# A change to a kernel

A Trainium2 kernel in raw Bass. Each change is traced through the code before it is run; then its result is given, and at the end why.

## The inputs

From the reference program:

~~~python
D_MODEL = 1024
BATCH = 1
SEQ = 512
DEPTH = 2
N_EVEN = (DEPTH + 1) // 2
N_ODD = DEPTH // 2
NSA_HEADS = 8
HEAD_DIM = 64
KV_GROUPS = 2
HEADS_PER_GROUP = NSA_HEADS // KV_GROUPS
N_BRANCH = 3
CMP_BLOCK = 32
CMP_STRIDE = 16
CMP_HIDDEN = 128
SEL_BLOCK = 64
SEL_TOPK = 8
WINDOW = 512
Q_BLOCK = 128
FORCE_BONUS = 1e4
NEG = -1e30
POOL_WIDTH = D_MODEL // 2
POOL_WINDOWS = (2, 4, 8, 16)
POOL_GROUPS = len(POOL_WINDOWS)
POOL_GROUP_DIM = POOL_WIDTH // POOL_GROUPS
NSA_WIDTH = NSA_HEADS * HEAD_DIM
KV_WIDTH = KV_GROUPS * HEAD_DIM
GATE_WIDTH = NSA_HEADS * N_BRANCH
IN_WIDTH = NSA_WIDTH + N_BRANCH * 2 * KV_WIDTH + GATE_WIDTH + POOL_WIDTH
MIX_WIDTH = NSA_WIDTH + POOL_WIDTH
CONV_WIDTH = 31
FFN_HIDDEN = -(-8 * D_MODEL // (3 * 256)) * 256
DEPTH_2 = 1
GLA_HEADS = 4
GLA_DK = 64
GLA_DV = 128
GLA_QK_DIM = GLA_HEADS * GLA_DK
GLA_V_DIM = GLA_HEADS * GLA_DV
GATE_RANK = 16
GATE_NORMALIZER = 16.0
CHUNK = 64
CONV_DIM = 512
CONV_WIDTH_2 = 3
IN_DIM = sum(IN_SPLITS)
def setup_inputs(seed=0):
    out = dict(first_inputs(seed))
    for name, value in second_inputs(seed + 1).items():
        if name != "x":
            out[name + "_2"] = value
    return out
def setup_inputs(seed=0):
    import zlib
    import numpy as np
    out = dict(_drawn_inputs(seed))
    spreads = {}
    factors = {'cmp_pos_k': 8.0,
     'conv_b_pw1': 3.768,
     'conv_ln_b': 4.489,
     'conv_b_pw2': 2.701,
     'b_gate_2': 3.8,
     'gn_g_2': 3.755,
     'ln3_g_2': 27.76}
    for name, (base, spread) in spreads.items():
        noise = np.random.default_rng([zlib.crc32(name.encode()), seed]).standard_normal(out[name].shape)
        drawn = base * np.exp(spread * noise) if base else spread * noise
        out[name] = __import__('jax').numpy.asarray(drawn.astype(out[name].dtype))
    for name, factor in factors.items():
        out[name] = (out[name] * factor).astype(out[name].dtype)
    return out
~~~

## The kernel

This version passes the check below. Parts that the changes do not touch are left out, as marked.

~~~python
from contextlib import ExitStack
import concourse.bass as bass
from concourse import mybir
F32 = mybir.dt.float32
F32R = mybir.dt.float32r
ALU = mybir.AluOpType
ACT = mybir.ActivationFunctionType
AXX = mybir.AxisListType.X
P = 128
S = 512
TB = S // P
D = 1024
KD = D // P
SLOT = 2048
NH, GR, HPG, DH = 8, 2, 4, 64
NCMP = 31
# ... lines 17 to 24 left out
STRIP = 32
NS = P // STRIP
OWN = 3
# ... lines 28 to 32 left out
PHASES = [
    ("kvc", 1, 2), ("q", 2, 2), ("ck", 1, 1), ("ua", 1, 2), ("cv", 1, 1), ("gate", 1, 1), ("ub", 1, 2),
    ("kvs", 1, 2), ("kvw", 1, 2), ("pool", 1, 4), ("mix", 4, 2),
    ("up1", KF, 2), ("dn1", 16, 0.5), ("pw1", 8, 2), ("pw2", 4, 2), ("up2", KF, 2), ("dn2", 16, 0.5),
# ... lines 37 to 39 left out
N0, T0, F0 = {}, {}, {}
# ... lines 41 to 65 left out
MIX, FFN1, CONVIN, LN, FFN2, FINAL, GLAIN, FFN3, PLE, OUT = range(10)
OFF = {3: 0, 2: 512, 0: 896, 1: 1024}
BOTH = P + CONV * KD
class Chain:
    def __init__(self, eng, sem):
        self.eng, self.sem, self.base, self.j = eng, sem, 0, 0
    def link(self, ins, behind=0):
        ins.then_inc(self.sem, 1)
        self.j += 1
        self.eng.wait_ge(self.sem, self.base + (self.j - behind))
    def loop(self, i, per, first=0):
        self.before = self.base + self.j
# ... lines 78 to 81 left out
def petaps(m):
    return PELAST if m == KD - 1 else PETAPS
def program(nc, t):
    ctx = ExitStack()
    with ctx:
# ... lines 87 to 89 left out
        def sem(name):
            if name not in sems:
                sems[name] = ctx.enter_context(nc.semaphore(name))
            return sems[name]
# ... lines 94 to 103 left out
        ident = sb("ident", [P, P])
# ... lines 105 to 111 left out
        tok_rstd = wtap[:, 1, 0:TB]
        spare = wtap[:, 1, CONV - 1:CONV]
        tok_first, tok_sum = wtap[:, 1, TB:2 * TB], wtap[:, 1, 2 * TB:3 * TB]
# ... lines 115 to 145 left out
        wgate = t2[:, 1, 0:KD * STRIP].rearrange("p (k c) -> p k c", c=STRIP)
# ... lines 147 to 153 left out
        z, zc, mean, zsum, z4, diag, z0_hi, minus = region([
            ("z", [P, 2, CPAD + S], F32), ("zc", [P, KD, S], F32), ("mean", [P, S], F32), ("zsum", [P, S], F32),
            ("z4", [P, 2, NS, S + PELAST - NS], F32), ("diag", [P, 2, NS * (PELAST // NS), STRIP], F32),
# ... lines 157 to 170 left out
        state = qkd[:, :, :].rearrange("p c (n v) -> p c n v", v=GDV)
        pf_hi, pf_lo = region([("pf_hi", [P, 2, S], F32R), ("pf_lo", [P, 2, S], F32R)])
        ps = [ctx.enter_context(nc.psum_tensor(f"ps{i}", [P, S], F32)) for i in range(8)]
        silu = ps[4], ps[6]
        raw_full = [sem("raw_full0"), sem("raw_full1")]
        hi_done, split_done = sem("hi_done"), sem("split_done")
        panel_done, tile_done, bank_free = sem("panel_done"), sem("tile_done"), sem("bank_free")
# ... lines 178 to 183 stand in the diff
                if not (isinstance(n, int) and n < 2):
                    sp.wait_ge(split_done, n - 1)
                for dst, src in halves:
                    sp.dma_start(dst, src).then_inc(raw_full[slot], 16)
            def slot8(s):
                return raw[:, s].rearrange("p (k j c) -> p k j c", k=KD, j=2)
            def cols256(w, c0, s):
# ... lines 191 to 201 left out
            def looped(name, count, halves):
                with sp.Fori(0, count // 2) as i:
# ... lines 204 to 207 left out
            first_w = cols256(w, bass.ds(512, 256), 0)
            sp.dma_start(par[:, 0:P], t["par"][:, 0:P]).then_inc(sem("gains_in"), 16)
            for half in range(2):
                sp.dma_start(*first_w[half]).then_inc(sem(f"w{half}_in"), 16)
                for c in (2 * half, 2 * half + 1):
                    sp.dma_start(x[:, 2 * c:2 * c + 2, :], t["x"][:, 2 * c:2 * c + 2, :]).then_inc(sem(f"x{c}_in"), 16)
            load(1, 1, cols256(w, bass.ds(0, 256), 1))
            sp.dma_start(par[:, P:], t["par"][:, P:]).then_inc(sem("par_in"), 16)
            sp.dma_start(ident[:, :], t["ident"]).then_inc(sem("ident_in"), 16)
            load(2, 0, cols256(w, bass.ds(256, 256), 0))
# ... lines 218 to 222 left out
            straight("ua", 1, lambda i, s: cols256(w, bass.ds(1304, 256), s))
            compress_w("cv")
            straight("gate", 1, lambda i, s: [
                (raw[:, s, 0:KD * STRIP].rearrange("p (k c) -> p k c", c=STRIP)[:, a:a + 4],
                 w.rearrange("(k p) n -> p k n", p=P)[:, a:a + 4, 1280:1280 + STRIP]) for a in (0, 4)])
            straight("ub", 1, lambda i, s: cols256(w, bass.ds(1560, 256), s))
            for j, name in enumerate(("kvs", "kvw")):
                straight(name, 1, lambda i, s: cols256(w, bass.ds(768 + 256 * j, 256), s))
# ... lines 231 to 233 left out
            looped("mix", 4, lambda i, s: cols256(t["mix_w_out"][0], bass.ds(i * 256, 256), s))
            def ffn(up, dn, wg, wu, wd, off):
                looped(up, KF, lambda i, s: pair2(wg, bass.ds(i * 128, 128), wu, bass.ds(off + i * 128, 128), s))
# ... lines 237 to 239 left out
                with sp.Fori(0, KD) as m:
                    for h in range(2):
                        s = (n + h) % 2
                        load(2 * m + n + h, s, [
                            (r[s][:, 0:6, :], wdv[:, h, 0:6, bass.ds(m * P, P)]),
                            (r[s][:, 6:KHALF, :], wdv[:, h, 6:KHALF, bass.ds(m * P, P)])])
            def pair2(wa, c0, wb, c1, s):
                r = slot8(s)
                return [(r[:, :, 0, :], wa.rearrange("(k p) n -> p k n", p=P)[:, :, c0]),
                        (r[:, :, 1, :], wb.rearrange("(k p) n -> p k n", p=P)[:, :, c1])]
            ffn("up1", "dn1", t["ffn_w_gate"][0], t["ffn_w_up"][0], t["ffn_w_down"][0], 0)
            w = t["conv_w_pw1"][0]
            def stack(m):
# ... lines 253 to 262 stand in the diff
                if m >= 2:
# ... lines 264 to 269 stand in the diff
            ffn("up2", "dn2", t["ffn_w_gate"][1], t["ffn_w_up"][1], t["ffn_w_down"][1], 0)
            w2 = t["w_in_2"][0]
            straight("glr", 1, lambda i, s: [
                (slot8(s)[:, a:a + 4, 0, 0:16], w2.rearrange("(k p) n -> p k n", p=P)[:, a:a + 4, 1536:1552])
                for a in (0, 4)])
            straight("qk2", 2, lambda i, s: cols256(w2, bass.ds(256 * i, 256), s))
            straight("v2", 2, lambda i, s: cols256(w2, bass.ds(512 + 256 * i, 256), s))
            straight("cb2", 2, lambda i, s: cols256(w2, bass.ds(1552 + 256 * i, 256), s))
            looped("ccx", 4, lambda i, s: pair(w2, bass.ds(i * 128 + 2064, 128), bass.ds(i * 128 + 2576, 128), s))
            straight("g2", 2, lambda i, s: cols256(w2, bass.ds(1024 + 256 * i, 256), s))
            looped("mix2", 4, lambda i, s: cols256(t["w_out_2"][0], bass.ds(i * 256, 256), s))
            ffn("up3", "dn3", t["w_gate_upffn_2"][0], t["w_gate_upffn_2"][0], t["w_down_2"][0], FH)
            def ple(i, s):
                r = raw[:, s, 0:1280].rearrange("p (k c) -> p k c", c=P)
                return [(r[:, 0:8], t["w_ple_gate_2"][0].rearrange("(k p) n -> p k n", p=P)[:, :, bass.ds(i * P, P)]),
                        (r[:, 8:10], t["w_ple_proj_2"][0].rearrange("(k p) n -> p k n", p=P)[:, :, bass.ds(i * P, P)])]
            looped("ple", 8, ple)
            for k in range(KD):
                sp.wait_ge(sem("y_ready"), k + 1)
                sp.dma_start(t["out"][:, k, :], x[:, k, :]).then_inc(sem("y_out"), 16)
            sp.wait_ge(sem("y_out"), 16 * KD)
        @block.gpsimd
        def _(pool):
# ... lines 293 to 297 left out
            for dst, src in ((w2c[:, 0], t["cmp_k_w2"][0]), (w2c[:, 1], t["cmp_v_w2"][0]), (cbias[:, :, :], t["cbias"]),
                             (cvalid[:, :, :], t["cvalid"]), (dist[:, :], t["dist"]), (slopes[:, :], t["slopes"]),
                             (pinv[:, :], t["pinv"])):
                pool.dma_start(dst, src).then_inc(sem("att_consts"), 16)
# ... lines 302 to 304 left out
            def biases_of(r):
                if r >= 2:
                    pool.wait_ge(sem("s_taken"), 3 * (2 * r - 2))
                for g in range(GR):
                    c = r + g * HPG
                    ins = pool.tensor_tensor(biases[r % 2][g], dist[:, :], slopes[:, c:c + 1].broadcast_to([P, S]),
# ... lines 311 to 314 left out
            for gi in range(4):
                pool.wait_ge(bank_free, T0["ua" if gi < 2 else "ub"] + gi % 2 + 5)
                src, lo, w = up[:, gi], 0, 2 << gi
                for lev in range(gi + 1):
# ... lines 319 to 321 left out
                    own.link(pool.tensor_tensor(dst[:, lo:], src[:, lo:], src[:, lo - step:PPAD + S - step], ALU.add))
                    src = dst
                pool.tensor_scalar(src[:, PPAD + w:], src[:, PPAD + w:], 1.0 / w, None, ALU.mult)
                own.link(pool.tensor_tensor(src[:, PPAD:PPAD + w], src[:, PPAD:PPAD + w], pinv[:, 0:w], ALU.mult))
                pool.tensor_tensor(up[:, gi, PPAD:], src[:, PPAD:], up[:, gi, PPAD:], ALU.subtract)\
# ... lines 327 to 330 left out
            pool.wait_ge(panel_done, N0["pw1"])
            pool.wait_ge(sem("par_in"), 16)
            pool.memset(zsum[:, :], 0.0).then_inc(sem("zsum_ready"), 1)
            def add_channels(i, m):
                if m:
                    pool.wait_ge(sem("zc_ready"), m + 3)
                pool.wait_ge(sem("zsum_ready"), i + 1)
                pool.tensor_tensor(zsum[:, :].unsqueeze(1), zsum[:, :].unsqueeze(1), zc[:, m:m + 1, :], ALU.add)\
                    .then_inc(sem("zsum_ready"), 1)
                pool.wait_ge(sem("sq_ready"), 8 * LN + i + 1)
                pool.wait_ge(sem("sq_added"), 8 * LN + i)
                pool.tensor_tensor(sqacc[:, :], sqacc[:, :], sq[:, i % 2], ALU.add).then_inc(sem("sq_added"), 1)
            def diagonals(m):
                j = m % 2
                n = N0["pw1"] + m + 1
                pool.wait_ge(hi_done, n + 1)
                pool.wait_ge(split_done, n)
                pool.tensor_tensor(wlo[:, n % 2], raw[:, n % 2], whi[:, n % 2].bitcast(F32), ALU.subtract)\
                    .then_inc(split_done, 1)
                pool.wait_ge(sem("conv_done"), m + 1)
                eye = par[:, COL["strip_eye"]:COL["strip_eye"] + STRIP].unsqueeze(1)
                parts = [(0, NS * PETAPS // NS, COL["strip_taps"] + m * PETAPS)]
                if m == KD - 1:
                    parts.append((PETAPS, PELAST - PETAPS, COL["strip_last"]))
                for first, count, c in parts:
                    ins = pool.tensor_tensor(diag[:, j, first:first + count], eye.broadcast_to([P, count, STRIP]),
                                             par[:, c:c + count].unsqueeze(2).broadcast_to([P, count, STRIP]), ALU.mult)
                ins.then_inc(sem("diag_ready"), 1)
                if m == KD - 1:
                    pool.wait_ge(sem("ln_act"), 1 + 1)
# ... lines 361 to 369 stand in the diff
            for k in range(OWN, KD):
                pool.tensor_tensor(zc[:, k:k + 1, :], zc[:, k:k + 1, :], mean[:, :].unsqueeze(1), ALU.subtract)\
                    .then_inc(sem("ln_pool"), 1)
            pool.wait_ge(bank_free, T0["qk2"] + 4)
            pool.dma_start(wgu[:, :], t["w_gate_up_2"][0]).then_inc(sem("gla_consts"), 16)
            pool.dma_start(glm[:, :, :], t["glm"]).then_inc(sem("gla_consts"), 16)
            pool.memset(scan1[:, :], 1.0).then_inc(sem("gla_set"), 1)
# ... lines 377 to 380 left out
            def distance(lev):
# ... lines 382 to 387 left out
                ends = b3[:, :, last:last + 1].broadcast_to([P, 2 * S // (2 * m), 2 * m])
                pool.tensor_tensor(d3, *((b3, ends) if lev < len(LEVELS) else (ends, b3)), ALU.subtract)\
                    .then_inc(sem("dd_ready"), 1)
                pool.wait_ge(sem("dd_ready"), lev + 1)
            def short_conv(k):
                pool.wait_ge(sem("ccx_ready"), k + 1)
                for tap in range(3):
                    col = COL["conv_w_2"] + tap * 4 + k
                    own.link(pool.tensor_tensor(t3[:, min(tap, 1)], ccx[:, k % 2, tap:tap + S],
                                                par[:, col:col + 1].broadcast_to([P, S]), ALU.mult))
                    if tap:
                        own.link(pool.tensor_tensor(t3[:, 0], t3[:, 0], t3[:, 1], ALU.add))
# ... lines 400 to 412 left out
        def _(act):
            seq = Chain(act, sem("act_seq"))
            def hi(n, i=0, cols=SLOT):
# ... lines 416 to 418 left out
                act.activation(whi[:, n % 2, 0:cols], raw[:, n % 2, 0:cols], ACT.Copy).then_inc(hi_done, 1)
            def square(q, k, src, kk=None):
                if q or k >= 2:
                    act.wait_ge(sem("sq_added"), k + (8 * q - 1))
                act.activation(sq[:, (k if kk is None else kk) % 2], src, ACT.Square).then_inc(sem("sq_ready"), 1)
            def cast(dst, src, name, scale=1.0):
                act.activation(dst, src, ACT.Copy, scale=scale).then_inc(sem(name), 1)
            def gain(q, k):
                return par[:, bass.ds(NORMS[q] + k, 1)]
            def root(q):
                act.wait_ge(sem("sumsq"), q + (0 if q > LN else 1))
                act.activation(rstd[:, :], ps[4][:, :], ACT.Sqrt, bias=(eps5 if q == LN else eps6)[:, :],
                               scale=1.0 / D).then_inc(sem("std_ready"), 1)
            def root_tokens(q):
                act.wait_ge(sem("sumsq"), q + (0 if q > LN else 1))
                act.activation(tok_rstd, ps[4][:, 0:TB], ACT.Sqrt, bias=(eps5 if q == LN else eps6)[:, :],
                               scale=1.0 / D).then_inc(sem("std_ready"), 1)
            act.wait_ge(sem("consts_set"), 1)
            act.activation(wtap[:, 0, 0:1], eps5[:, :], ACT.Copy)
            act.wait_ge(sem("gains_in"), 16)
            for half in range(2):
                act.wait_ge(sem(f"w{half}_in"), 16)
                a = slice(half * SLOT // 2, (half + 1) * SLOT // 2)
                act.activation(whi[:, 0, a], raw[:, 0, a], ACT.Copy).then_inc(hi_done if half else sem("w0_hi"), 1)
# ... lines 443 to 447 left out
            for k in range(KD):
                square(MIX, k, x[:, k])
# ... lines 450 to 486 left out
            act.activation(acc[:, 1], ps[5][:, :], ACT.Copy).then_inc(sem("cmp_act"), 1)
            keys(1, "kvw")
            act.wait_ge(sem("cmp_pe"), 8)
            act.activation(acc[:, 3], ps[7][:, :], ACT.Copy).then_inc(sem("cmp_act"), 1)
# ... lines 491 to 497 left out
            def copy_pt(p, g):
# ... lines 499 to 502 left out
                act.activation(pts[g][:, 0:512], ps[4][:, :], ACT.Copy).then_inc(sem("pt_a"), 1)
                act.wait_ge(sem("pt_ready"), 3 * u + 3)
                act.activation(pts[g][:, 1024:1280], ps[6][:, 0:256], ACT.Copy).then_inc(sem("pt_a"), 1)
# ... lines 506 to 525 left out
            def late(q, name, use, ahead=0):
                for i in range(4):
                    if i >= ahead:
                        hi(N0[name] + i + 1)
                    for k in (2 * i, 2 * i + 1):
# ... lines 531 to 538 left out
                        square(q, k, x[:, k])
            late(FFN1, "mix", 0)
            def ffn(f, q, up_, dn, qn):
                hi(N0[up_] + 1)
                root(q)
                def hidden(i, j, more):
# ... lines 545 to 547 left out
                    cast(hid_hi[:, bass.ds(2 * i + j, 1), :], t1[:, j], "hidden_hi")
# ... lines 549 to 555 left out
                with act.Fori(0, 2) as i:
                    for j in range(4):
# ... lines 558 to 560 left out
                        xk = x[:, bass.ds(4 * i + j, 1), :]
                        if qn == FINAL:
# ... lines 563 to 566 left out
                            cast(act_hi[:, bass.ds(4 * i + j, 1), :], xk, f"xhi{GLAIN}",
                                 par[:, bass.ds(4 * i + (BOTH + j), 1)])
                        else:
                            square(qn, 4 * i + j, xk, j)
                            cast(act_hi[:, bass.ds(4 * i + j, 1), :], xk, f"xhi{qn}", gain(qn, 4 * i + j))
            ffn(0, FFN1, "up1", "dn1", CONVIN)
            hi(N0["pw1"] + 1)
            root(CONVIN)
            for m in range(KD):
                if m:
                    hi(N0["pw1"] + m + 1)
                b = COL["conv_b_pw1"] + 8 + m
# ... lines 579 to 604 stand in the diff
                    act.wait_ge(sem("zlo"), k - 1)
                seq.link(act.activation(silu[k % 2][:, :], t1[:, k % 2], ACT.Silu,
                                        scale=par[:, COL["conv_ln_g"] + k:COL["conv_ln_g"] + k + 1],
                                        bias=par[:, COL["conv_ln_b"] + k:COL["conv_ln_b"] + k + 1]))
                cast(act_hi[:, k], silu[k % 2][:, :], "zhi")
            late(FFN2, "pw2", 1, 1)
            ffn(1, FFN2, "up2", "dn2", FINAL)
            hi(N0["glr"] + 1)
            act.wait_ge(sem("sumsq"), FINAL)
            act.activation(tok_first, ps[4][:, 0:TB], ACT.Sqrt, bias=eps6[:, :], scale=1.0 / D)\
                .then_inc(sem("std_ready"), 1)
            act.wait_ge(sem("second_sum"), 1)
            act.activation(tok_rstd, tok_sum, ACT.Sqrt, bias=eps6[:, :], scale=1.0 / D).then_inc(sem("std_ready"), 1)
            def decay(lev):
# ... lines 619 to 621 left out
                seq.link(act.activation(ex[:, :], dd[:, :], ACT.Abs))
# ... lines 623 to 626 left out
            seq.link(act.activation(la2[:, :], la[:, :], ACT.Abs))
            seq.link(act.activation(la2[:, :], la2[:, :], ACT.Exp, scale=-1.0))
# ... lines 629 to 672 left out
            def ple(i, j, more):
# ... lines 674 to 678 left out
                square(OUT, 2 * i + j, x[:, bass.ds(2 * i + j, 1), :], j)
# ... lines 680 to 686 left out
        def _(pe):
# ... lines 688 to 691 left out
            def slot(n, k, width=256, c0=0):
                a = slice(k * width + c0, k * width + c0 + P)
# ... lines 694 to 696 left out
            def tile(T, i4, lhs, rhs, ks, sig, start=True, stop=True, act_wait=None, last=True):
                if start:
                    pe.wait_ge(bank_free, i4 + (T + 1))
                for k in ks:
                    if act_wait:
                        pe.wait_ge(*(act_wait(k) if callable(act_wait) else (sem(act_wait), k + 1)))
                    ins = mm3(bank(T)[:, :], lhs(k), rhs(k), start and k == ks[0], stop and k == ks[-1])
                if last:
                    ins.then_inc(sig, 1)
            def panel2(name, j, i=0, lhs=None, act_wait=None, after=None, ks=range(KD)):
                n, T = N0[name] + j, T0[name] + 2 * j
                pe.wait_ge(split_done, 2 * i + (n + 1))
                for c in range(2):
                    f = lhs(n, c) if lhs else (lambda k: slot(n, k, 256, c * P))
                    tile(T + c, 4 * i, f, act_k, ks, panel_done if c else tile_done,
                         act_wait=act_wait if c == 0 else None)
                    if c == 0 and after:
                        after()
            def first_panel(name, act_wait, mid=None):
# ... lines 716 to 718 left out
                for k in range(KD):
# ... lines 720 to 722 left out
                    for c in range(2):
                        ins = mm3(bank(T + c)[:, :], slot(n, k, 256, c * P), act_k(k), k == 0, k == KD - 1)
                        if k == KD - 1:
                            ins.then_inc(panel_done if c else tile_done, 1)
            def last_panel(name):
# ... lines 728 to 731 left out
                for k in range(KD):
                    mm3(bank(T + 1)[:, :], slot(n, k, 256, P), act_k(k), k == 0, k == KD - 1)\
# ... lines 734 to 742 left out
            def repeat_rstd(count, src=tok_rstd, dst=5):
                pe.wait_ge(sem("tok_inv"), count)
                for b in range(TB):
                    ins = pe.matmul(ps[dst][:, b * P:(b + 1) * P], src[:, b:b + 1].broadcast_to([P, P]),
                                    ident[:, :], start=True, stop=True)
# ... lines 748 to 759 left out
            panel2("q", 1)
            def compress(j, name):
# ... lines 762 to 765 left out
                for k in range(16):
                    w_hi, w_lo = slot(n, k, P)
                    pe.matmul(bank(T)[:, 0:124], w_hi, cmp[:, k].rearrange("p j n -> p (j n)"), start=k == 0, stop=False)
                    ins = pe.matmul(bank(T)[:, 0:62], w_lo, cmp[:, k, 0], start=False, stop=k == 15)
# ... lines 770 to 799 left out
            def compressed_transposes():
                pe.wait_ge(sem("cmp_dve"), 4)
                for g in range(GR):
                    for b in range(TB):
                        ins = pe.transpose(ps[4 + g][:, b * P:(b + 1) * P],
                                           s_sb[:, 0, b * 256 + g * P:b * 256 + (g + 1) * P], ident[:, :])
# ... lines 806 to 811 left out
            def values(br, name, out):
                pe.wait_ge(bank_free, T0[name] + 6)
                for kb in range(TB):
                    ins = pe.transpose(out[:, kb * P:(kb + 1) * P], vf[:, br, kb * P:(kb + 1) * P], ident[:, :])
                ins.then_inc(sem("vT_ready"), 1)
            compress(0, "ck")
            panel2("ua", 0, after=compressed_keys)
# ... lines 819 to 823 left out
            for k in range(KD):
                g = k % NS
                ins = pe.matmul(bank(T)[g * STRIP:(g + 1) * STRIP, :], wgate[:, k], x[:, k], start=k < NS,
                                stop=k >= KD - NS)
            ins.then_inc(panel_done, 1)
            panel2("ub", 0, after=gates_and_compressed_values)
            panel2("kvs", 0, after=compressed_transposes)
# ... lines 831 to 833 left out
            panel2("kvw", 0, after=lambda: values(0, "kvs", ps[6]))
# ... lines 835 to 859 left out
            def transposed(p, g):
                u = 2 * p + g
                pe.wait_ge(sem("p_ready"), u + 1)
                for kbs, bk, name, count in (((0,), 4, "pt_a", 2 * u - 1), ((1, 3), 5, "pt_v", u), ((2,), 6, "pt_a", 2 * u)):
# ... lines 864 to 866 left out
                    for kb in kbs:
                        for qb in range(kb, TB):
                            ins = pe.transpose(ps[bk][:, c:c + P], probs(p, g, qb)[:, kb * P:(kb + 1) * P], ident[:, :])
# ... lines 870 to 914 left out
            for k in range(4):
                for b in range(TB):
                    ins = pe.transpose(ps[4 + k][:, b * P:(b + 1) * P], acc[:, b, k * P:(k + 1) * P], ident[:, :])
                ins.then_inc(sem("oT_ready"), 1)
            panel2("mix", 0, ks=[4, 5, 6, 7, 0, 1, 2, 3],
                   act_wait=lambda k: (sem("y_lo"), k - 3) if k >= 4 else (sem("o_lo"), k + 1))
            panel2("mix", 1)
            panel2("mix", 0, 1)
            last_panel("mix")
            def ffn(f, q, up_, dn):
                first_panel(up_, f"act{q}", lambda: sumsq(q))
                panel2(up_, 1)
                with pe.Fori(1, KF // 2) as i:
                    for j in range(2):
                        panel2(up_, j, i)
# ... lines 930 to 940 left out
            first_panel("pw1", f"act{CONVIN}", lambda: sumsq(CONVIN))
            panel2("pw1", 1)
            def convolve(m):
                j = m % 2
                pe.wait_ge(sem("diag_ready"), m + 1)
                pe.wait_ge(sem(f"z_stacked{j}"), 16 * NS * (m // 2 + 1))
                pe.wait_ge(sem("zc_ready"), m + 1)
                if m:
                    pe.wait_ge(sem("ln_act"), 1)
                    pe.matmul(ps[5 + j][:, :], minus[:, :], z0_hi[:, :], start=True, stop=False)
                groups = petaps(m) // NS
                for q in range(groups):
                    for i in range(NS):
# ... lines 954 to 967 stand in the diff
                                    start=start and b == 0, stop=not start, skip_group_check=True)
                return ins
            offsets = bank(T0["pw1"] + 13)
            pe.wait_ge(sem("zsum_ready"), KD)
            add_tokens(offsets, zsum, True)
            pe.wait_ge(sem("sq_added"), 8 * LN + 7)
            add_tokens(ps[5], sqacc, True)
            pe.wait_ge(sem("zc_ready"), KD + 2)
            add_tokens(offsets, zc[:, KD - 1]).then_inc(sem("ln_pe"), 1)
# ... lines 977 to 988 stand in the diff
            last_panel("pw2")
            ffn(1, FFN2, "up2", "dn2")
            n = N0["glr"]
            pe.wait_ge(split_done, n + 1)
            tile(T0["glr"], 0, lambda k: slot(n, k), act_k, range(KD), panel_done, act_wait=f"act{GLAIN}")
            pe.wait_ge(sem("sq_added"), 8 * GLAIN + 8)
            for c, part in enumerate((sqacc, rstd)):
# ... lines 996 to 999 left out
            def both_scales():
                repeat_rstd(3)
                repeat_rstd(3, tok_first, 6)
            panel2("qk2", 0, after=both_scales)
# ... lines 1004 to 1008 left out
            panel2("qk2", 1)
            def values(half):
# ... lines 1011 to 1015 left out
                for w in (2 * half, 2 * half + 1):
                    for h in range(GH):
                        ins = pe.transpose(ps[4 + w % 2][:, h * P:(h + 1) * P], v2f[:, h, w * P:(w + 1) * P],
                                           ident[:, :])
# ... lines 1020 to 1076 left out
            panel2("v2", 0)
            panel2("v2", 1)
            level(0)
            for j in range(2):
                panel2("cb2", j)
                values(j)
                level(1 + j)
            for j in range(2):
                panel2("ccx", j)
                self_scores(j)
                level(3 + j)
            panel2("ccx", 2)
            level(5)
            panel2("ccx", 3)
            pe.wait_ge(sem("kd_ready"), len(LEVELS) + 1)
            for c in range(2):
                for w in range(TB):
                    ins = pe.transpose(ps[4 + c][:, w * P:(w + 1) * P], kd[:, c * S + w * P:c * S + (w + 1) * P],
                                       ident[:, :])
                ins.then_inc(sem("kdT_ready"), 1)
            panel2("g2", 0, after=lambda: updates(range(4)))
            updates(range(4, NCH - 1))
            panel2("g2", 1, after=outputs)
# ... lines 1100 to 1106 left out
            for h in range(GH):
                for b in range(TB):
                    c = h * TB + b
                    ins = pe.matmul(ps[4 + (h + 1) % 4][:, b * P:(b + 1) * P],
                                    head_rstd[:, c:c + 1].broadcast_to([P, P]), ident[:, :], start=True, stop=True)
                ins.then_inc(sem("go_scale"), 1)
            panel2("mix2", 0, ks=[4, 5, 6, 7, 0, 1, 2, 3],
                   act_wait=lambda k: (sem("yc_lo"), k - 3) if k >= 4 else (sem("go_lo"), k + 1))
            panel2("mix2", 1)
            panel2("mix2", 0, 1)
# ... lines 1117 to 1135 left out
        def _(ve):
            seq = Chain(ve, sem("dve_seq"))
            def lo(n, i=0, cols=SLOT):
                ve.wait_ge(hi_done, 2 * i + (n + 1))
                a = slice(0, cols)
                ve.tensor_tensor(wlo[:, n % 2, a], raw[:, n % 2, a], whi[:, n % 2, a].bitcast(F32), ALU.subtract)\
                    .then_inc(split_done, 1)
            def first(name, j, i=0):
                ve.wait_ge(tile_done, 2 * i + (F0[name] + j + 1))
                return bank(T0[name] + 2 * j)
            def second(name, j, i=0):
                ve.wait_ge(panel_done, 2 * i + (N0[name] + j + 1))
                return bank(T0[name] + 2 * j + 1)
            def scaled(dst, src, parts=slice(0, P)):
                ve.tensor_tensor(dst, src[parts, :], rstd[parts, :], ALU.mult).then_inc(bank_free, 1)
# ... lines 1151 to 1156 left out
            def gain(q, k):
                return par[:, bass.ds(NORMS[q] + k, 1)]
            def low(dst, src, high, wait, count, sig, scale=None):
                ve.wait_ge(sem(wait), count)
                if scale is None:
                    ve.tensor_tensor(dst, src, high.bitcast(F32), ALU.subtract).then_inc(sem(sig), 1)
                else:
                    ve.scalar_tensor_tensor(out=dst, in0=src, scalar=scale, in1=high.bitcast(F32), op0=ALU.mult,
                                            op1=ALU.subtract).then_inc(sem(sig), 1)
            def low_norm(q, k):
                low(act_lo[:, k], x[:, k], act_hi[:, k], f"xhi{q}", k + 1, f"act{q}", gain(q, k))
            def inv(q):
                ve.wait_ge(sem("std_ready"), q + 1)
                ve.memset(sqacc[:, :], 0.0)
                seq.link(ve.reciprocal(rstd[:, :], rstd[:, :]))
            def inv_tokens(q, count):
                ve.wait_ge(sem("std_ready"), q + 1)
                ve.reciprocal(tok_rstd, tok_rstd).then_inc(sem("tok_inv"), 1)
# ... lines 1175 to 1184 left out
            seq.link(ve.memset(sqacc[:, :], 0.0))
            ve.wait_ge(sem("gains_in"), 16)
            for half in range(2):
                a = slice(half * SLOT // 2, (half + 1) * SLOT // 2)
                ve.wait_ge(hi_done if half else sem("w0_hi"), 1)
                ve.tensor_tensor(wlo[:, 0, a], raw[:, 0, a], whi[:, 0, a].bitcast(F32), ALU.subtract)\
# ... lines 1191 to 1201 left out
            def spread(j):
# ... lines 1203 to 1206 left out
                seq.link(ins)
            def blocks(j):
                pos = par[:, COL["cmp_pos_v" if j else "cmp_pos_k"]:][:, 0:16]
                for g in range(GR):
                    for h in range(2):
                        src = c2[:, g, 16 * h:16 * h + 16 * NCMP].rearrange("p (n l b) -> p l n b", l=8, b=2)[:, :, :, 0]
                        ins = ve.tensor_tensor(cmpf[:, 8 * h:8 * h + 8, g * NCMP:(g + 1) * NCMP], src,
                                               pos[:, 8 * h:8 * h + 8].unsqueeze(2).broadcast_to([P, 8, NCMP]),
# ... lines 1215 to 1218 left out
            def compressed_sum(j, name):
                out = bank(T0[name])
# ... lines 1221 to 1227 left out
            spread(0)
# ... lines 1229 to 1231 left out
            for i in range(2):
                for c in range(2):
                    src = (second if c else first)("q", i)
                    ve.scalar_tensor_tensor(out=q_f[:, 2 * i + c], in0=src[:, :], scalar=DH ** -0.5, in1=rstd[:, :],
# ... lines 1236 to 1258 left out
            for a, sig in ((0, hi_done), (4, split_done)):
                g = par[:, COL["mix_norm"] + a:COL["mix_norm"] + a + 4].unsqueeze(2).broadcast_to([P, 4, STRIP])
# ... lines 1261 to 1269 left out
            seq.link(ins)
            c3 = cs.rearrange("p (a n) -> p a n", n=NCP)
            def over(v):
                return v.unsqueeze(2).broadcast_to([P, 32, NCP])
            seq.link(ve.tensor_reduce(cmx[:, :], c3, AXX, ALU.max))
            ve.tensor_tensor(c3, c3, over(cmx[:, :]), ALU.subtract).then_inc(sem("cmp_dve"), 1)
            ve.wait_ge(panel_done, N0["gate"] + 1)
            scaled(t3[:, 0], bank(T0["gate"]))
            lo(N0["kvs"])
            ve.wait_ge(sem("cmp_act"), 1)
            seq.link(ve.tensor_reduce(csm[:, :], c3, AXX, ALU.add))
            seq.link(ve.reciprocal(csm[:, :], csm[:, :]))
# ... lines 1282 to 1292 left out
            seq.link(ins)
            seq.link(ve.tensor_tensor(c3, c3, over(csm[:, :]), ALU.mult))
            for b in range(TB):
                pb = s_sb[:, 0, b * 256:(b + 1) * 256].rearrange("p (h n) -> p h n", n=NCP)
                ins = ve.tensor_tensor(pb, pb, cvalid[:, b, :].unsqueeze(1).broadcast_to([P, 8, NCP]), ALU.mult)
# ... lines 1298 to 1311 left out
            def copy_v(br, src):
                ve.wait_ge(sem("vT_ready"), br + 1)
                ve.tensor_copy(v_tm[:, br, :, :].rearrange("p k c -> p (k c)"), src[:, :]).then_inc(sem("v_copied"), 1)
# ... lines 1315 to 1347 left out
            def factors(p):
                ve.wait_ge(sem("p_ready"), 2 * p + 2)
                r, b = p // 2, p % 2
                seq.link(ve.reciprocal(rec[:, :, :], sm[:, p % 2]))
                gates = g_tm[:, :, :].rearrange("p b (g c) -> p g b c", g=GR)[:, :, :, 3 * r + 1 + b]
                seq.link(ve.tensor_tensor(rg[:, :, :], rec[:, :, :], gates, ALU.mult))
            def scale_out(p):
# ... lines 1355 to 1357 left out
                ve.tensor_tensor(otmp, ps[7][:, :].rearrange("p (g b d) -> p g b d", g=GR, b=TB),
                                 rg[:, :, :].unsqueeze(3).broadcast_to([P, GR, TB, DH]), ALU.mult)\
# ... lines 1360 to 1403 left out
            def late(q, name, bias=None, ahead=0):
                for i in range(4):
                    if i >= ahead:
                        lo(N0[name] + i + 1)
                    for c in range(2):
                        k = 2 * i + c
                        src = (second if c else first)(name, i)
                        if bias is None:
                            ve.tensor_tensor(x[:, k], x[:, k], src[:, :], ALU.add).then_inc(bank_free, 1)
                        else:
                            ve.scalar_tensor_tensor(out=x[:, k], in0=src[:, :], scalar=par[:, bias + k:bias + k + 1],
# ... lines 1415 to 1423 left out
            def ffn(f, q, up_, dn, qn):
                lo(N0[up_] + 1)
                inv(q)
                def hidden(i, j, more):
# ... lines 1428 to 1432 left out
                    k = bass.ds(2 * i + j, 1)
                    ve.wait_ge(sem("hidden_hi"), 2 * i + (KF * f + j + 1))
                    ve.tensor_tensor(hid_lo[:, k, :], t1[:, j], hid_hi[:, k, :].bitcast(F32), ALU.subtract)\
# ... lines 1436 to 1443 left out
                if qn == FINAL:
# ... lines 1445 to 1447 left out
                    seq.link(ve.memset(rstd[:, :], 0.0))
                with ve.Fori(0, 2) as i:
                    for j in range(4):
# ... lines 1451 to 1454 left out
                        xk = x[:, bass.ds(k, 1), :]
                        ve.tensor_tensor(xk, xk, bank(T0[dn] + j)[:, :], ALU.add).then_inc(bank_free, 1)
                        kk = bass.ds(k, 1)
                        if qn == FINAL:
# ... lines 1459 to 1463 left out
                            low(act_lo[:, kk, :], xk, act_hi[:, kk, :], f"xhi{GLAIN}", k + 1, f"act{GLAIN}",
                                par[:, bass.ds(BOTH + k, 1)])
# ... lines 1466 to 1470 left out
            ve.memset(z[:, 0, 0:CPAD], 0.0).then_inc(sem("conv_done"), 2)
            ve.memset(z[:, 1, 0:CPAD], 0.0).then_inc(sem("zc_ready"), 2)
            inv(CONVIN)
            sums = (ps[4], ps[7])
            def gate_and_value(m):
                value, gate = first("pw1", m), bank(T0["pw1"] + 2 * m + 1)
                ve.tensor_tensor(value[:, :], value[:, :], rstd[:, :], ALU.mult).then_inc(sem("glu_value"), 1)
                ve.wait_ge(panel_done, N0["pw1"] + m + 1)
                ve.tensor_tensor(t2[:, m % 2], gate[:, :], rstd[:, :], ALU.mult).then_inc(sem("glu_gate"), 1)
            def glu(m):
                value, b = bank(T0["pw1"] + 2 * m), COL["conv_b_pw1"] + m
                ve.wait_ge(sem("glu_value"), m + 1)
                ve.wait_ge(sem("glu_sig"), m + 1)
                if m >= 2:
                    ve.wait_ge(sem(f"z_stacked{m % 2}"), 16 * NS * (m // 2))
                ve.scalar_tensor_tensor(out=z[:, m % 2, CPAD:], in0=value[:, :], scalar=par[:, b:b + 1],
                                        in1=t3[:, m % 2], op0=ALU.add, op1=ALU.mult).then_inc(sem("z_ready"), 1)
                ve.wait_ge(sem("z_ready"), m + 1)
            def taps(m, which):
                j, start = m % 2, petaps(m)
                for tap in which:
# ... lines 1492 to 1499 left out
                    else:
                        if tap == start + 2:
                            ve.wait_ge(bank_free, T0["pw1"] + 2 * m + 6)
                        out = t1[:, j] if tap == CONV - 2 else total[:, :]
                        ins = ve.scalar_tensor_tensor(out=out, in0=zt, scalar=w, in1=total[:, :], op0=ALU.mult,
                                                      op1=ALU.add)
                    seq.link(ins, behind=int(tap < CONV - 1))
            def combine(m):
                ve.wait_ge(sem("conv_done"), m + 3)
                ve.tensor_tensor(zc[:, m], t1[:, m % 2], ps[5 + m % 2][:, :], ALU.add).then_inc(sem("zc_ready"), 1)
            middle, late_taps = CONV - 9, CONV - 4
            gate_and_value(0)
# ... lines 1512 to 1523 stand in the diff
                last = sums[(CONV - 1 - petaps(m)) % 2]
                seq.link(ve.tensor_tensor(t1[:, m % 2], last[:, :], t1[:, m % 2], ALU.add))
            combine(KD - 1)
            offsets, spread = bank(T0["pw1"] + 13), bank(T0["pw1"] + 12)
            ve.wait_ge(sem("ln_pe"), 1 + 1)
            ve.tensor_scalar(tok_first, offsets[:, 0:TB], 1.0 / D, None, ALU.mult).then_inc(sem("ln_dve"), 1)
            ve.wait_ge(sem("ln_dve"), 1)
            seq.link(ve.tensor_tensor(tok_sum, tok_first, tok_first, ALU.mult))
# ... lines 1532 to 1544 stand in the diff
                    if k >= 2:
                        ve.wait_ge(sem("zhi"), k - 1)
                    if k >= OWN:
                        ve.wait_ge(sem("ln_pool"), 1 + k - OWN + 1)
                    ve.tensor_tensor(t1[:, k % 2], zc[:, k], ps[7][:, :], ALU.mult).then_inc(sem("ln_scaled"), 1)
                if k:
                    low(act_lo[:, k - 1], silu[(k - 1) % 2][:, :], act_hi[:, k - 1], "zhi", k, "zlo")
# ... lines 1552 to 1556 left out
            ve.wait_ge(sem("std_ready"), FINAL + 1)
            seq.link(ve.reciprocal(tok_first, tok_first))
            seq.link(ve.tensor_tensor(tok_sum, ps[4][:, TB:2 * TB], tok_first, ALU.mult))
            ve.tensor_tensor(tok_sum, tok_sum, tok_first, ALU.mult).then_inc(sem("second_sum"), 1)
            ve.memset(sqacc[:, :], 0.0)
            ve.wait_ge(sem("std_ready"), GLAIN + 1)
            seq.link(ve.reciprocal(tok_rstd, tok_rstd))
            ve.tensor_tensor(tok_rstd, tok_rstd, tok_first, ALU.mult).then_inc(sem("tok_inv"), 2)
            ve.wait_ge(sem("rstd_repeated"), 2)
            seq.link(ve.tensor_copy(rstd[:, :], ps[5][:, :]))
# ... lines 1567 to 1572 left out
            scaled(glr[:, :], bank(T0["glr"]), slice(0, 16))
            for i, dst in enumerate((q2, k2)):
# ... lines 1575 to 1583 left out
                for c in range(2):
                    src = (second if c else first)("qk2", i)
                    ve.scalar_tensor_tensor(out=dst[:, c], in0=src[:, :], scalar=1.0 if i else GDK ** -0.5,
# ... lines 1587 to 1592 left out
            seq.link(ve.scalar_tensor_tensor(out=la[:, :], in0=la[:, :], scalar=0.0, in1=la2[:, :], op0=ALU.min,
                                             op1=ALU.subtract))
            seq.link(ve.tensor_tensor_scan(bc[:, :], scan1[:, :], la[:, :], 0.0, ALU.mult, ALU.add))
# ... lines 1596 to 1604 left out
            def add_level(lev):
                m = LEVELS[lev]
                for h in range(2):
                    ve.wait_ge(sem("lev_scores"), 2 * lev + h + 1)
                    tmp = t1[:, h, :]
                    seq.link(ve.tensor_tensor(tmp.rearrange("p (a c) -> p a c", c=CH),
                                              ps[6 + h][:, :].rearrange("p (a c) -> p a c", c=CH),
                                              glm[:, lev, :].unsqueeze(1).broadcast_to([P, 2 * TB, CH]), ALU.mult))
# ... lines 1613 to 1617 left out
            def add_self(c):
                for half in range(2):
                    ve.wait_ge(sem("self_scores"), 2 * c + half + 1)
                    tmp, dst = t1[:, half, :], at[:, 2 * half + c]
                    seq.link(ve.tensor_tensor(tmp.rearrange("p (w t) -> p w t", w=TB),
                                              ps[4 + half][:, :].rearrange("p (w t) -> p w t", w=TB),
                                              ident[:, :].unsqueeze(1).broadcast_to([P, TB, P]), ALU.mult))
# ... lines 1625 to 1660 left out
            for i in range(4):
# ... lines 1662 to 1668 left out
                else:
# ... lines 1670 to 1672 left out
                    seq.link(ve.tensor_tensor(qe[:, :], q2f, la2[:, :], ALU.mult))
# ... lines 1674 to 1696 left out
            ve.reciprocal(head_rstd[:, :], head_rstd[:, :]).then_inc(sem("go_rstd"), 1)
            for k in range(4):
                low(act_lo[:, 4 + k], cbt[:, k], act_hi[:, 4 + k], "yc_hi", k + 1, "yc_lo")
            for h in range(GH):
                ve.wait_ge(sem("go_scale"), h + 1)
                seq.link(ve.tensor_tensor(gla_o[:, h], gla_o[:, h], ps[4 + (h + 1) % 4][:, :], ALU.mult))
# ... lines 1703 to 1718 left out
            def ple(i, j, more):
                scaled(t1[:, j], first("ple", j, i))
                src = second("ple", j, i)
                ve.wait_ge(sem("ple_sig"), 2 * i + (j + 1))
                ve.tensor_tensor(t2[:, j], src[:, :], t3[:, j], ALU.mult).then_inc(bank_free, 1)
                ve.wait_ge(bank_free, 4 * i + (T0["ple"] + 2 * j + 6))
                xk = x[:, bass.ds(2 * i + j, 1), :]
# ... lines 1726 to 1738 left out
_CONSTS = ["par", "ident", "dist", "slopes", "cbias", "cvalid", "pinv", "glm"]
# ... lines 1740 to 1742 left out
def constants():
# ... lines 1744 to 1758 left out
    return {
        "ident": np.eye(P, dtype=f),
        "dist": np.where(d >= 0, d, 1e30).astype(f),
        "slopes": np.broadcast_to(-slope, (P, NH)).astype(f),
        "cbias": cb.reshape(P, TB, 256).astype(f),
        "cvalid": valid.astype(f),
        "pinv": np.broadcast_to(1.0 / np.arange(1, PPAD + 1), (P, PPAD)).astype(f),
        "glm": glm,
    }
def columns(inputs):
# ... lines 1769 to 1779 left out
    taps = taps.reshape(8, NS, KD, NS, STRIP).transpose(2, 0, 3, 4, 1).reshape(KD, 8 * NS, P)
    put(COL["strip_taps"], taps[:, 0:PETAPS])
    put(COL["strip_last"], taps[KD - 1, PETAPS:PELAST])
    put(COL["strip_eye"], np.repeat(np.eye(STRIP, dtype=np.float32), NS, axis=1))
    put(COL["gate_eye"], np.tile(np.eye(STRIP, dtype=np.float32), (1, NS)))
# ... lines 1785 to 1807 left out
~~~

## The check

Each version is built for the chip and then run in the instruction-level simulator with its race detector on. The run must end, and the outputs must be finite and agree with the reference within bounds. A version can fail by a data race, a semaphore race, a deadlock, NaN or inf, wrong values, a read of memory that it has not written, or a refusal by the build. The simulator fills memory that was never written with NaN and refuses most reads of bytes that still belong to an earlier tile.

## Change 1, to the kernel above

~~~diff
--- before.py
+++ after.py
@@ -178,6 +178,9 @@
         def bank(tile):
             return ps[tile % 4]
         block = ctx.enter_context(nc.Block())
+        def shifted(b, i, width):
+            src = z[i * STRIP:(i + 1) * STRIP, b, 0:width]
+            return bass.AP(src.tensor, src.offset, [src.ap[0], [1, NS], src.ap[1]])
         @block.sync
         def _(sp):
             def load(n, slot, halves):
@@ -253,10 +256,8 @@
                 b, width = m % 2, S + petaps(m) - NS
                 sp.wait_ge(sem("z_ready"), m + 1)
                 sp.wait_ge(sem("conv_done"), m + 1)
-                for i in range(NS):
-                    src = z[i * STRIP:(i + 1) * STRIP, b, 0:width]
-                    shifted = bass.AP(src.tensor, src.offset, [src.ap[0], [1, NS], src.ap[1]])
-                    sp.dma_start(z4[:, b, i, 0:width], shifted).then_inc(sem(f"z_stacked{b}"), 16)
+                for i in range(NS if m < KD - 1 else NS // 2):
+                    sp.dma_start(z4[:, b, i, 0:width], shifted(b, i, width)).then_inc(sem(f"z_stacked{b}"), 16)
             for m in range(KD):
                 n = N0["pw1"] + m
                 load(n, n % 2, pair(w, bass.ds(m * 128, 128), bass.ds(m * 128 + D, 128), n % 2))
@@ -264,6 +265,8 @@
                     stack(m - 2)
             for i in range(4):
                 n = N0["pw2"] + i
+                if i == 2:
+                    sp.wait_ge(sem(f"z_stacked{(KD - 1) % 2}"), 16 * NS * KD // 2)
                 load(n, n % 2, cols256(t["conv_w_pw2"][0], bass.ds(i * 256, 256), n % 2))
                 if i < 2:
                     stack(KD - 2 + i)
@@ -361,9 +364,11 @@
                     pool.tensor_tensor(zc[:, 0:1, :], zc[:, 0:1, :], mean[:, :].unsqueeze(1), ALU.add)\
                         .then_inc(sem("ln_pool"), 1)
                     pool.wait_ge(sem("ln_pool"), 1)
+                    add_channels(KD - 4, KD - 3)
                     add_channels(KD - 3, 0)
-                if m >= 2:
-                    add_channels(m - 2 if m < KD - 1 else KD - 2, m - 1)
+                    add_channels(KD - 2, KD - 2)
+                elif m >= 3:
+                    add_channels(m - 3, m - 2)
             for m in range(KD):
                 diagonals(m)
             pool.wait_ge(sem("ln_act"), 2 + 1)
@@ -579,26 +584,34 @@
                 act.wait_ge(sem("glu_gate"), m + 1)
                 act.activation(t3[:, m % 2], t2[:, m % 2], ACT.Sigmoid, bias=par[:, b:b + 1])\
                     .then_inc(sem("glu_sig"), 1)
-                if m == 1:
+                if m == 2:
                     act.wait_ge(sem("zc_ready"), 3)
                     cast(z0_hi[:, :], zc[:, 0], "ln_act")
                 if m == KD - 1:
                     act.wait_ge(sem("ln_pe"), 1)
                     act.activation(mean[:, :], bank(T0["pw1"] + 12)[:, :], ACT.Copy).then_inc(sem("ln_act"), 1)
-                    act.wait_ge(sem("ln_pool"), 1)
-                    square(LN, KD - 3, zc[:, 0])
-                if m >= 2:
-                    act.wait_ge(sem("zc_ready"), m + 2)
-                    square(LN, m - 2 if m < KD - 1 else KD - 2, zc[:, m - 1])
+                    b, width = m % 2, S + petaps(m) - NS
+                    act.wait_ge(sem("z_ready"), m + 1)
+                    act.wait_ge(sem("conv_done"), m + 1)
+                    for i in range(NS // 2, NS):
+                        act.dma_start(z4[:, b, i, 0:width], shifted(b, i, width)).then_inc(sem(f"z_stacked{b}"), 16)
+                if m >= 3:
+                    act.wait_ge(sem("zc_ready"), m + 1)
+                    square(LN, m - 3, zc[:, m - 2])
+            act.wait_ge(sem("ln_pool"), 1)
+            square(LN, KD - 3, zc[:, 0])
+            act.wait_ge(sem("zc_ready"), KD + 1)
+            square(LN, KD - 2, zc[:, KD - 2])
             hi(N0["pw2"] + 1)
             act.activation(spare, eps5[:, :], ACT.Sqrt)
             act.wait_ge(sem("zc_ready"), KD + 2)
             square(LN, KD - 1, zc[:, KD - 1])
-            act.wait_ge(sem("ln_pe"), 2 + 1)
-            act.activation(mean[:, :], ps[4][:, :], ACT.Copy).then_inc(sem("ln_act"), 1)
             act.wait_ge(sem("ln_dve"), 1 + 1)
             act.activation(tok_rstd, tok_rstd, ACT.Sqrt, bias=eps5[:, :]).then_inc(sem("std_ready"), 1)
             seq.link(act.activation(spare, eps5[:, :], ACT.Silu))
+            act.wait_ge(sem("ln_pe"), 2 + 2)
+            act.activation(mean[:, :], ps[4][:, :], ACT.Copy).then_inc(sem("ln_act"), 1)
+            act.wait_ge(sem("ln_act"), 3)
             for k in range(KD):
                 act.wait_ge(sem("ln_scaled"), k + 1)
                 if k >= 2:
@@ -954,14 +967,15 @@
                         ins = pe.matmul(ps[5 + j][i * STRIP:(i + 1) * STRIP, :], diag[:, j, q * NS + i, :],
                                         z4[:, j, i, q * NS:q * NS + S], start=m == 0 and q == 0, stop=q == groups - 1)
                 ins.then_inc(sem("conv_done"), 1)
-            for m in range(2, KD):
-                convolve(m - 2)
+            panel2("pw1", 2)
+            for m in range(3, KD):
+                convolve(m - 3)
                 panel2("pw1", m)
             pe.wait_ge(bank_free, T0["pw1"] + 14 + 4)
             pe.matmul(bank(T0["pw1"] + 12)[:, :], minus[:, :], z0_hi[:, :], start=True, stop=True)\
                 .then_inc(sem("ln_pe"), 1)
-            convolve(KD - 2)
-            convolve(KD - 1)
+            for m in range(KD - 3, KD):
+                convolve(m)
             def add_tokens(out, src, start=False):
                 for b in range(TB):
                     ins = pe.matmul(out[:, b:b + 1], src[:, b * P:(b + 1) * P], ones[:, 0:1],
@@ -977,12 +991,14 @@
             pe.wait_ge(sem("sq_ready"), 8 * LN + 8)
             add_tokens(ps[5], sq[:, (KD - 1) % 2]).then_inc(sem("sq_added"), 1)
             pe.wait_ge(sem("ln_dve"), 1)
-            for out in (ps[4], bank(T0["pw1"] + 12)):
+            def spread_mean(out):
                 for b in range(TB):
                     ins = pe.matmul(out[:, b * P:(b + 1) * P], tok_first[:, b:b + 1].broadcast_to([P, P]), ident[:, :],
                                     start=True, stop=True)
                 ins.then_inc(sem("ln_pe"), 1)
+            spread_mean(bank(T0["pw1"] + 12))
             repeat_rstd(1, tok_rstd, 7)
+            spread_mean(ps[4])
             first_panel("pw2", "zlo")
             panel2("pw2", 1)
             panel2("pw2", 0, 1)
@@ -1512,12 +1528,14 @@
             glu(0)
             for m in range(KD):
                 taps(m, range(petaps(m), middle))
-                if m:
-                    combine(m - 1)
+                if m >= 2:
+                    combine(m - 2)
                 taps(m, range(middle, late_taps))
                 if m < KD - 1:
                     gate_and_value(m + 1)
                 taps(m, range(late_taps, CONV - 2))
+                if m == KD - 1:
+                    combine(m - 1)
                 if m < KD - 1:
                     glu(m + 1)
                 taps(m, range(CONV - 2, CONV))
@@ -1532,13 +1550,12 @@
             ve.wait_ge(sem("sq_added"), 8 * LN + 8)
             ve.scalar_tensor_tensor(out=tok_rstd, in0=ps[5][:, 0:TB], scalar=1.0 / D, in1=tok_sum, op0=ALU.mult,
                                     op1=ALU.subtract).then_inc(sem("ln_dve"), 1)
-            ve.wait_ge(sem("ln_pe"), 2 + 2)
-            for k in range(2):
+            ve.wait_ge(sem("std_ready"), LN + 1)
+            ve.reciprocal(tok_rstd, tok_rstd).then_inc(sem("tok_inv"), 1)
+            ve.wait_ge(sem("ln_pe"), 2 + 1)
+            for k in range(OWN):
                 ins = ve.tensor_tensor(zc[:, k], zc[:, k], spread[:, :], ALU.subtract)
             seq.link(ins)
-            ve.wait_ge(sem("std_ready"), LN + 1)
-            ve.reciprocal(tok_rstd, tok_rstd).then_inc(sem("tok_inv"), 1)
-            seq.link(ve.tensor_tensor(zc[:, 2], zc[:, 2], spread[:, :], ALU.subtract))
             ve.wait_ge(sem("rstd_repeated"), 1)
             for k in range(KD + 1):
                 if k < KD:
~~~

### Trace

1. Hunks in order (KD=8, NS=4, OWN=3, LN=3, j=m%2).
- `shifted` becomes a shared helper with the same pattern on `z`.
- `stack(7)` on SP issues strips 0,1 only; `z4`, `z_stacked1`.
- SP waits `z_stacked1` ≥ 16·4·8//2 = 256 before pw2 load 2.
- Pool `add_channels` runs one trip later; `zsum`, `sqacc`, `sq_added`.
- ACT: `z0_hi` cast moves to m=2; strips 2,3 of block 7 are issued from ACT; squares are delayed; the `ps[4]`→`mean` copy moves behind Sqrt and Silu, waits `ln_pe` 4, then `ln_act` 3.
- PE: `convolve` lags three panels; `ps[5]`, `ps[6]`.
- PE: `spread_mean` order becomes bank 12, `repeat_rstd` into `ps[7]`, `ps[4]`.
- DVE: `combine` lags two trips; `t1`, `zc`, `zc_ready`.
- DVE: reciprocal first, `ln_pe` 3, three subtractions.

2. `z_stacked1` counts. Blocks 1,3,5 give 3·64 = 192; block 7 gives 32 from SP and 32 from ACT, total 256. `convolve(7)` waits `16 * NS * (m // 2 + 1)` = 256, the full total, as does the new SP wait. Can block 7's increments help meet the 192 threshold? ACT's DMAs wait `z_ready` 8, given by `glu(7)`, which waits `z_stacked1` ≥ 16·4·3 = 192 first. `convolve(5)` waits 192, and ACT waits `conv_done` 8 = 2 + six convolves, so `convolve(5)` has finished reading `z4[:, 1]`. The Trainium skill, "DMA: Bandwidth & Descriptors", lists ACT as a hardware-DGE issuer; the copy is SBUF to SBUF in F32 without a cast. The two queues write different strips.

3. `t1` under the delayed `combine`. `combine(m)` reads `t1[:, m % 2]`. In trip m, `combine(m - 2)` reads `t1[:, j]`, and `out = t1[:, j] if tap == CONV - 2` overwrites it in `taps(m, range(CONV - 2, CONV))`. With CONV=31, taps 22..28 lie between, each linked with `behind=1`, so later DVE instructions have completed before tap 29 issues. Lines 1492–1499 are left out. Does an early tap write `t1`? The closing line `t1 = last + t1` and `sums[(CONV - 1 - petaps(m)) % 2]` show two running sums in `ps[4]` and `ps[7]`, with tap 29 writing `t1`. On the printed lines `t1[:, j]` survives until `combine(m-2)`.

4. Order of combines: 0 (trip 2), 1..5 (trips 3..7), 6 late in trip 7, 7 after the loop. `zc_ready` starts at 2, so `combine(c)` makes it c+3. `convolve(m)` waits `zc_ready` m+1, which is `combine(m-2)`, the last reader of `ps[5+j]`. ACT `zc_ready` m+1 for `zc[:, m-2]`: m=3 gives 4 = `combine(1)`; m=7 gives 8 = `combine(5)`. `KD + 1` = 9 matches `zc[:, 6]`, and `KD + 2` = 10 matches `zc[:, 7]`.

5. Deadlock between PE and DVE? PE order: panels 0,1,2, convolve 0, panel 3, convolve 1, panel 4, …, convolve 4, panel 7, the `minus` matmul, convolves 5,6,7. DVE trip 1 `gate_and_value(2)` needs panel 2, which precedes convolve 0. Trip 2: `combine(0)` needs `conv_done` 3, from convolve 0, which needs `diag_ready` 1 and `stack(0)`. SP issues `stack(0)` after load 2, which needs only `split_done` from `diagonals(0)`. Convolve 1 needs `ln_act` 1: ACT m=2 needs `glu_gate` 3 (trip 1) and `zc_ready` 3 (trip 2). ACT m=3 then needs `glu_gate` 4, later in trip 2, from panel 3, which precedes convolve 1. Trip 3 `combine(1)` follows.

6. Panel inputs. Panel m needs `wlo` from `diagonals(m-1)`, whose subtraction comes before its `conv_done` m wait. Pool reaches `diagonals(m)` after `conv_done` ≥ m, meaning convolve m-3. Panel m+1 follows convolve m-2, so that holds. `diagonals(m-1)` also runs `add_channels(m-4, m-3)`, needing `combine(m-3)` in trip m-1, which needs convolve m-3; that stands before panel m on PE, so panel m+1's input is not blocked by itself. `hi(m+1)` on ACT follows the square of trip m-1, needing `sq_added` from an earlier `add_channels`. SP: `stack(m-2)` waits `z_ready` m-1 and `conv_done` m-1 (convolve m-4) and blocks load m+1; both are older than panel m. Convolve m-2 needs that stack, issued after load m, whose data panel m already used.

7. The end of the loop. ACT m=7 waits `ln_pe` 1, after panel 7 and `bank_free` T0+18. In the old order that matmul also stood directly after panel 7; the increments of `bank_free` here are in left-out lines (ACT 416–418 aside, DVE taps). `tap == start + 2` waits `bank_free` T0+2m+6, so the value T0+18 is present by trip 6's first taps, before `combine(4)`; the increments come from trip 6's left-out taps, not from `combine(5)`. Then convolve 5 needs `diag_ready` 6, `stack(5)` (after load 7), `combine(3)`. ACT's `z_ready` 8 needs `glu_sig` 8, given before; `conv_done` 8 comes from convolve 5. Convolve 6 needs `stack(6)` after pw2 load 0 and `combine(4)`. Convolve 7 needs `diag_ready` 8, given before Pool's `ln_act` 2 wait, and `stack(7)` after pw2 load 1, which needs `split_done` from `diagonals(6)`. SP's new wait depends on ACT's DMAs, none of which need pw2 load 2.

8. Square and sum indices. ACT squares i=0..4 of `zc[1..5]`, i=5 of `zc[0]`, i=6 of `zc[6]`, i=7 of `zc[7]`. Pool: (0,1),(1,2),(2,3),(3,4) for m=3..6, then (4,5),(5,0),(6,6). These pair exactly. `square(LN, k)` waits `sq_added` 8·3+k−1, so slot k%2 was consumed. Pool increments `ln_pool` before `add_channels(4, 5)`; ACT squares 4 before waiting `ln_pool`, and square 5 needs `sq_added` 24+4 from `add_channels(3, 4)`. `zsum_ready` reaches 1+7 = 8 = KD. The write to `zc[:, 0]` by Pool follows `ln_act` 2, after the `z0_hi` cast read it.

9. `ln_pe`: 1 `minus`, 2 offsets, 3 bank 12, 4 `ps[4]`. DVE waits 3 for `spread` = bank 12; ACT waits 4 for `ps[4]`. `repeat_rstd` needs `tok_inv` 1, from the reciprocal, which needs `std_ready`, from ACT's Sqrt after `ln_dve` 2; all now precede the `ln_pe` waits. `ps[7]` and `ps[4]` as `sums` were last read before `combine(7)`. Bank 12 is rewritten after `ln_dve` 1, long after ACT's `ln_act` 2 copy, which Pool awaited before `zsum_ready` 8. `mean` is overwritten after Pool's read, closed by `ln_pool` 1.

10. `ps[4]` is also `silu[0]`. ACT reads it for `mean`, then writes Silu; `act.wait_ge(sem("ln_act"), 3)` orders them, and the write follows PE's via `ln_pe` 4. `first_panel("pw2")` reuses bank 12's PSUM only after `zlo`, which follows the subtractions through `seq.link(ins)`. `zc[:, 0:3]` readers (squares, Pool sums) finished under `sq_added` 32. Bank 13, `offsets`, is written after `zsum_ready` 8, as before.

11. No printed line gives a fault. The riskiest new access is ACT's DMA into `z4[:, 1, 2:4]`, closed by `conv_done` 8, `z_ready` 8 and the 256 wait; next is `t1`, resting partly on left-out tap lines. The version should pass.

Verdict before the run: it passes the check (chance of passing: 71 in 100).

### Result

The version passed the check. It also gave the right result on a Trainium2 chip.

## Why change 1 passed

A near version failed with a data race:

~~~text
PsumBankConflict: PSUM bank conflict (core 0): Activation READ(ps1) and the earlier DVE READ(ps1) both use PSUM bank 1, partitions 0-31, and nothing orders them: the earlier instruction is DVE instruction #662 and engine Activation is only synchronized with DVE instructions through #658.
Prior Instruction I-8734 : DVE TensorTensor out=[dt.float32@zc_set+1024:[[4096, 128], [1, 512]]] in=[dt.float32@zc_set+1024:[[4096, 128], [1, 512]], dt.float32@ps1_set:[[512, 128], [1, 512]]] op=AluOpType.subtract  update:S[dve_seq]++1
[cut]
~~~

From that version to this one:

~~~diff
--- before.py
+++ after.py
@@ -609,7 +609,8 @@
             act.wait_ge(sem("ln_dve"), 1 + 1)
             act.activation(tok_rstd, tok_rstd, ACT.Sqrt, bias=eps5[:, :]).then_inc(sem("std_ready"), 1)
-            act.wait_ge(sem("ln_pe"), 2 + 1)
-            act.activation(mean[:, :], bank(T0["pw1"] + 12)[:, :], ACT.Copy).then_inc(sem("ln_act"), 1)
             seq.link(act.activation(spare, eps5[:, :], ACT.Silu))
+            act.wait_ge(sem("ln_pe"), 2 + 2)
+            act.activation(mean[:, :], ps[4][:, :], ACT.Copy).then_inc(sem("ln_act"), 1)
+            act.wait_ge(sem("ln_act"), 3)
             for k in range(KD):
                 act.wait_ge(sem("ln_scaled"), k + 1)
@@ -991,10 +992,12 @@
             add_tokens(ps[5], sq[:, (KD - 1) % 2]).then_inc(sem("sq_added"), 1)
             pe.wait_ge(sem("ln_dve"), 1)
-            pe.wait_ge(sem("ln_act"), 2)
-            for b in range(TB):
-                ins = pe.matmul(bank(T0["pw1"] + 12)[:, b * P:(b + 1) * P], tok_first[:, b:b + 1].broadcast_to([P, P]),
-                                ident[:, :], start=True, stop=True)
-            ins.then_inc(sem("ln_pe"), 1)
+            def spread_mean(out):
+                for b in range(TB):
+                    ins = pe.matmul(out[:, b * P:(b + 1) * P], tok_first[:, b:b + 1].broadcast_to([P, P]), ident[:, :],
+                                    start=True, stop=True)
+                ins.then_inc(sem("ln_pe"), 1)
+            spread_mean(bank(T0["pw1"] + 12))
             repeat_rstd(1, tok_rstd, 7)
+            spread_mean(ps[4])
             first_panel("pw2", "zlo")
             panel2("pw2", 1)
~~~

The change reorders the tail that spreads the token mean, and two engines read that spread: VectorE in `zc[:, k] - spread` and ScalarE in the copy into `mean`. The change keeps two copies. `spread_mean(bank(T0["pw1"] + 12))` raises `ln_pe` to 3 for VectorE; `spread_mean(ps[4])` raises it to 4, and ScalarE waits `2 + 2` and reads `ps[4]`. The two reads need no order because they use different banks.

The near version wrote only `bank(T0["pw1"] + 12)` and released both readers at `ln_pe` 3. ScalarE's last wait on VectorE was `ln_dve` 2, given before the subtractions. The message names that pair: Activation READ(ps1) against the DVE subtract on `zc` at offset 1024, which is `zc[:, 2]` (2·512).

The rule comes from the Trainium skill, "PSUM — Partial Sum Buffer": two engines on one bank and quadrant collide, reads against reads included, and colliding readers mostly get wrong data. The message agrees. The near version on a chip: not run.

`ps[4]` is also `silu[0]`, so `act.wait_ge(sem("ln_act"), 3)` orders ScalarE's copy before its Silu write; a version without it is not run.

The trace in hindsight. The forecast was right. Step 9 decided it: "DVE waits 3 for `spread`… ACT waits 4 for `ps[4]`", though it never stated the read-against-read bank rule, and step 11 ranked the `z4` DMA as riskiest. Step 9's "all now precede the `ln_pe` waits" holds for the waits for 3 and 4 that it names; VectorE's earlier `1 + 1` wait is not one of them. Step 5 is false in "which needs only `split_done` from `diagonals(0)`": load 2 waits for `split_done` `N0["pw1"] + 1`, a value that `diagonals(0)` itself waits for before raising it by one, so load 2 needs the earlier split of panel 0; no deadlock follows from this. Step 3 rested on left-out tap lines for `t1`; step 7 guessed that `bank_free` T0+18 comes from left-out taps. The run settles both: no race on `t1`, no deadlock.

To carry over. When a reordering moves a ScalarE or VectorE read of PSUM, list every engine that reads that bank in the same window: two readers on different engines need either separate banks or quadrants, or an order between them, such as a semaphore, even though neither writes.
